# A change to a kernel

A Trainium2 kernel in raw Bass. Each change is traced through the code before it is run; then its result is given, and at the end why.

## The inputs

From the reference program:

~~~python
D_MODEL = 1024
BATCH = 1
SEQ = 256
DEPTH = 2
N_EVEN = (DEPTH + 1) // 2
N_ODD = DEPTH // 2
A_WIDTH = D_MODEL // 2
A_HEADS = 4
A_HEAD_DIM = A_WIDTH // A_HEADS
MLSTM_CHUNK = 128
CONV_WIDTH = 5
B_WIDTH = D_MODEL - A_WIDTH
B_GROUPS = 4
B_GROUP_DIM = B_WIDTH // B_GROUPS
SGU_CHUNK = 128
AB_IN = 4 * A_WIDTH + 4 * A_HEADS + 2 * B_WIDTH
C_HEADS = 16
C_NOPE = 64
C_ROPE = 32
C_V = 64
Q_LORA = 384
KV_LORA = 256
C_IN = Q_LORA + KV_LORA + C_ROPE
ROPE_BASE = 10000.0
Q_BLOCK = 128
D_FF = 4 * D_MODEL
EPS = 1e-6
DEPTH_2 = 1
N_HEADS = 16
HEAD_DIM = D_MODEL // N_HEADS
N_MIXERS = 2
CHUNK = 64
LEFT_CHUNKS = 8
BAND = (LEFT_CHUNKS + 1) * CHUNK
REL_CLIP = 128
N_REL = (CHUNK - 1) + REL_CLIP + 1
D_FF_2 = int(math.ceil(D_MODEL * 8 / 3 / 256) * 256)
N_A_LAYERS = (DEPTH_2 + N_MIXERS - 1) // N_MIXERS
RMS_EPS = 1e-6
_drawn_inputs = setup_inputs
def setup_inputs(seed=0):
    out = dict(first_inputs(seed))
    for name, value in second_inputs(seed + 1).items():
        if name != "x":
            out[name + "_2"] = value
    return out
def setup_inputs(seed=0):
    import zlib
    import numpy as np
    out = dict(_drawn_inputs(seed))
    spreads = {}
    factors = {'ab_norm': 2.903,
     'ab_head_g': 7.141,
     'ab_v_g': 7.022,
     'ab_bs': 7.614,
     'c_norm': 8.0,
     'c_q_g': 8.0,
     'c_kv_g': 8.0,
     'g_pre_mix_2': 3.263,
     'g_post_mix_2': 3.514,
     'g_pre_ffn_2': 3.67,
     'g_post_ffn_2': 4.847}
    for name, (base, spread) in spreads.items():
        noise = np.random.default_rng([zlib.crc32(name.encode()), seed]).standard_normal(out[name].shape)
        drawn = base * np.exp(spread * noise) if base else spread * noise
        out[name] = __import__('jax').numpy.asarray(drawn.astype(out[name].dtype))
    for name, factor in factors.items():
        out[name] = (out[name] * factor).astype(out[name].dtype)
    return out
~~~

## The kernel

This version passes the check below. Parts that the changes do not touch are left out, as marked.

~~~python
import math
from contextlib import ExitStack
import concourse.bass as bass
import numpy as np
from concourse import mybir
F32 = mybir.dt.float32
F32R = mybir.dt.float32r
I32 = mybir.dt.int32
ALU = mybir.AluOpType
ACT = mybir.ActivationFunctionType
AX = mybir.AxisListType
P = 128
D = 1024
KB = D // P
S = 256
TB = S // P
PIECE = 2048
RING = 3
# ... lines 19 to 23 left out
C_H, C_NOPE, C_ROPE, C_V = 16, 64, 32, 64
C_QK = C_NOPE + C_ROPE
HALF = C_ROPE // 2
Q_LORA, KV_LORA = 384, 256
C_IN = Q_LORA + KV_LORA + C_ROPE
CH = 256
D_FF = 4096
FC = D_FF // CH
# ... lines 32 to 35 left out
QUAD = 32
ROWS = QUAD + A_H
D_FF2 = 2816
GC = D_FF2 // CH
P_QK, P_VA, P_VB, P_U, P_OA, P_AOUT = 0, 4, 6, 8, 10, 12
P_FFN0 = 16
P_CIN = P_FFN0 + 2 * FC
P_UQ = P_CIN + 3
P_UKV = P_UQ + 3
P_COUT = P_UKV + 2
P_FFN1 = P_COUT + 4
P_V2 = P_FFN1 + 2 * FC
P_QK2 = P_V2 + 4
P_O2 = P_QK2 + 8
P_GLU = P_O2 + 4
# ... lines 51 to 59 stand in the diff
       "ffn_norm": 29, "g_pre_mix_2": 45, "g_pre_ffn_2": 53, "final_norm": 61, "ab_conv": 69}
VECS = 69 + TAPS * KB
JOBS = {}
for _name, _n, _w in [("ab0", 1, D), ("ab1", 1, D), ("vb", 8, 128), ("ha", 8, 128), ("ffn00", 1, D), ("ffn01", 1, D),
                      ("c0", 1, D), ("c1", 1, D), ("cq0", 1, Q_LORA), ("ckv0", 1, KV_LORA),
                      ("cq1", 1, Q_LORA), ("ckv1", 1, KV_LORA), ("ffn10", 1, D),
                      ("ffn11", 1, D), ("fin0", 1, D), ("fin1", 1, D), ("pre0", 1, D), ("pre1", 1, D),
                      ("pm0", 1, D), ("pm1", 1, D), ("glu0", 1, D), ("glu1", 1, D), ("pf0", 1, D), ("pf1", 1, D)]:
    JOBS[_name] = (sum(v[1] for v in JOBS.values()), _n, _w)
JOB_AT = {name: i for i, name in enumerate(JOBS)}
# ... lines 70 to 73 left out
X_AT = {"ffn0": 0, "c": 4, "ffn1": 8, "fin": 12, "pre": 16, "glu": 20, "out": 24}
XN_AT = {T_AMIX: 0, T_LAT: 2}
ACC_AT = (0, 3, 6, 9, 12, 13)
PAIRS = {t: (2, 3, 0, 1) if t == T_AMIX else tuple(range(T_BANKS[t])) for t in range(len(T_BANKS))}
# ... lines 78 to 83 left out
def build(nc, d, out):
    ctx = ExitStack()
    with ctx:
        def sb(name, shape, dt=F32):
            return ctx.enter_context(nc.sbuf_tensor(name, shape, dt))
        def sem(name):
            return ctx.enter_context(nc.semaphore(name))
        psum = ctx.enter_context(nc.psum_tensor("psum", [P, 8, 512], F32))
        raw = sb("raw", [P, RING, PIECE])
        w_hi = sb("w_hi", [P, RING, PIECE], F32R)
        w_lo = sb("w_lo", [P, RING, PIECE], F32R)
        x = sb("x", [P, TB, D])
        xn = sb("xn", [P, TB, D])
        h_hi = sb("h_hi", [P, KB, S], F32R)
        h_lo = sb("h_lo", [P, KB, S], F32R)
        junk = sb("junk", [P, D])
# ... lines 100 to 103 left out
        ident = sb("ident", [P, P])
# ... lines 105 to 107 left out
        mone = sb("mone", [P, 1])
        ones = sb("ones", [P, P])
        diag = sb("diag", [P, TB, P])
        r_row = sb("r_row", [P, S])
        gain2 = sb("gain2", [P, KB])
        r_both = sb("r_both", [P, TB])
        n_stat = sum(v[1] for v in JOBS.values())
        ssq = sb("ssq", [P, n_stat])
        msq = sb("msq", [P, n_stat])
# ... lines 117 to 122 stand in the diff
        ang2 = sb("ang2", [P, 2, TB, HALF])
        trig = sb("trig", [P, 2, TB, HALF])
        rel_t = sb("rel_t", [H2, N_REL])
        rel_ext = sb("rel_ext", [H2, EXT])
# ... lines 127 to 176 left out
        def gate_groups(q, padded):
            if padded is None:
                return gw_raw[:, :, :].rearrange("p k (d e) -> p k d e", d=2)[:, :, :, q * A_H:(q + 1) * A_H]
            at = (1 - q) * 2 * QUAD
            return padded[:, :, at:at + 2 * QUAD].rearrange("p k (d c) -> p k d c", d=2)[:, :, :, 0:A_H]
        cc = Carve()
        q_tok = cc(TB, C_H * C_QK)
        kfT = cc(C_H, S)
        qfT = cc(C_H, S)
        v_tok = cc(TB, D)
        prob = cc(3, 2 * S)
        krr = cc(TB, C_QK)
        krs = cc(TB, C_ROPE)
        krT = cc(S)
# ... lines 191 to 216 left out
        piece_used = sem("piece_used")
# ... lines 218 to 244 left out
        rstd_ready = sem("rstd_ready")
        x_ready = sem("x_ready")
        xn_ready = sem("xn_ready")
        turned = sem("turned")
        h_hi_ready = sem("h_hi_ready")
        h_lo_ready = sem("h_lo_ready")
# ... lines 251 to 282 left out
        cin_half = sem("cin_half")
# ... lines 284 to 290 left out
        krr_ready = sem("krr_ready")
        krr_turned = sem("krr_turned")
        krT_ready = sem("krT_ready")
        kfT_rope = sem("kfT_rope")
        krr_zero = sem("krr_zero")
        evac_k = sem("evac_k")
        evac_k2 = sem("evac_k2")
        evac_vc = sem("evac_vc")
        evac_vc1 = sem("evac_vc1")
        evac_q = sem("evac_q")
# ... lines 301 to 306 stand in the diff
        evac_qk2 = sem("evac_qk2")
        evac_v2 = sem("evac_v2")
        bias_ready = sem("bias_ready")
        w_in = d["ab_w_in"][0].rearrange("(k p) n -> p k n", p=P)
        w_uv0 = 4 * A_W + 4 * A_H
        def rows_of(w, k0, k1):
            return w.rearrange("(k p) n -> p k n", p=P)[:, k0:k1, :]
# ... lines 314 to 319 left out
        for first, c0 in ((P_VA, 1024), (P_OA, 1536), (P_U, w_uv0), (P_VB, w_uv0 + B_W)):
            for j in range(2):
                half = 1 - j if first == P_OA else j
# ... lines 323 to 327 left out
        for j, (k0, k1) in enumerate(((0, 3), (3, 6), (6, 8))):
# ... lines 329 to 343 left out
        def part(t, n, a):
            w = width(n)
            return t[:, n % RING, 0:w].rearrange("p (a b) -> p a b", a=a)
# ... lines 347 to 355 left out
        def t_base(t):
            return sum(T_BANKS[:t])
        def turned_base(t):
            return sum(T_BANKS[s] for s in range(t) if s not in DIRECT)
# ... lines 360 to 363 left out
        def bank(b, n=1):
            return psum[:, b:b + n, :].rearrange("p b c -> p (b c)")
# ... lines 366 to 368 left out
        def gain(t, k):
            if t == T_AB:
                return col("ab_norm", k)
            if t == T_AMIX:
                return col("ab_head_g", k) if k < 4 else None
            if t == T_FFN0:
                return col("ffn_norm", k)
            if t == T_C:
                return col("c_norm", k)
            if t == T_LAT:
                return col("c_q_g", k) if k < 3 else col("c_kv_g", k - 3)
            if t == T_FFN1:
                return col("ffn_norm", 8 + k)
            if t == T_2:
                return gain2[:, k:k + 1]
            if t == T_GLU:
                return col("g_pre_ffn_2", k)
            return None
# ... lines 387 to 399 left out
        def _(sp):
# ... lines 401 to 435 left out
            sp.dma_start(halves[:, 0:KB // 2, :], SRC[P_QK][:, 0:KB // 2, :]).then_inc(first_half, 16)
            sp.dma_start(halves[:, KB // 2:, :], SRC[P_QK][:, KB // 2:, :]).then_inc(arrived[0], 16)
# ... lines 438 to 464 left out
            for tb in range(TB):
                for half in range(2):
                    cs = slice(half * 512, (half + 1) * 512)
                    sp.wait_ge(x_ready, X_AT["out"] + 2 * tb + half + 1)
# ... lines 469 to 471 left out
        def _(pool):
            steps = [0]
            def step(ins):
                steps[0] += 1
                ins.then_inc(pool_step, 1)
                pool.wait_ge(pool_step, steps[0])
# ... lines 478 to 486 left out
            def rms(name):
# ... lines 488 to 494 left out
                pool.tensor_tensor(rstd[:, c0:c0 + n], msq[:, c0:c0 + n], power, ALU.pow)\
                    .then_inc(rstd_ready, 1)
# ... lines 497 to 535 left out
            pool.wait_ge(rstd_ready, JOB_AT["vb"] + 1)
            pool.wait_ge(vg_loaded, 16)
            step(pool.tensor_tensor(groups, groups,
                                    rstd[:, c0:c0 + 8].unsqueeze(2).to_broadcast([P, 8, 128]), ALU.mult))
            pool.tensor_tensor(vb[:, :, :], vb[:, :, :], vg_row.unsqueeze(1).to_broadcast([P, TB, B_W]),
                               ALU.mult).then_inc(vbn_ready, 1)
            rms("ha")
            pool.wait_ge(rel_built, 1)
# ... lines 544 to 549 stand in the diff
            for name in ("ffn10", "ffn11", "fin0", "fin1", "pre0", "pre1"):
                if name == "ffn10":
                    pool.wait_ge(at_pv[0], C_H)
                    pool.wait_ge(rel_stored, 16)
# ... lines 554 to 564 left out
        def _(act):
            steps = [0]
            def step(ins):
                steps[0] += 1
                ins.then_inc(act_step, 1)
                act.wait_ge(act_step, steps[0])
            def hi(n):
                if n >= PIECES:
                    return
                act.wait_ge(arrived[n % RING], 16 * (n // RING + 1))
                if n >= RING:
                    act.wait_ge(piece_used, n - RING + 1)
                for dst, src in zip(views(n, w_hi, False), views(n, raw, True)):
                    ins = act.activation(dst, src, ACT.Copy)
                ins.then_inc(hi_ready, 1)
            def hi_quarter(n, c):
                if c == 0:
                    act.wait_ge(arrived[n % RING], 16 * (n // RING + 1))
                    act.wait_ge(piece_used, n - RING + 1)
# ... lines 584 to 587 left out
            def hi_loop(n0, i):
                slot = n0 % RING
                act.wait_ge(arrived[slot], 16 * (n0 // RING + 1) + 32 * i)
                act.wait_ge(piece_used, n0 - RING + 1 + 6 * i)
                act.activation(w_hi[:, slot, :], raw[:, slot, :], ACT.Copy).then_inc(hi_ready, 1)
            def turn(t, *part_of):
                part_of = part_of or (None,)
                for at, q in list(enumerate(PAIRS[t]))[slice(*part_of)]:
                    act.wait_ge(turned, turned_base(t) + at + 1)
                    if t == T_FFN0 and q == PAIRS[T_AMIX][3]:
                        act.wait_ge(piece_used, P_AOUT + 4)
                    for k in range(2 * q, min(2 * q + 2, T_BLOCKS[t])):
                        g = gain(t, k)
                        ins = act.activation(h_hi[:, k, :], bank(4 + q)[:, (k % 2) * S:(k % 2 + 1) * S], ACT.Copy,
                                             scale=1.0 if g is None else g)
                    ins.then_inc(h_hi_ready, 1)
            def mix_hi(t, q, pv, b):
                act.wait_ge(pv, 4 * q + 4)
                act.activation(mix_part(t, q, h_hi, g_hi), bank(b), ACT.Copy).then_inc(h_hi_ready, 1)
# ... lines 607 to 617 left out
            def row_out(n, b):
                act.wait_ge(row_spread, n + 1)
                act.activation(r_row[:, :], bank(b)[:, 0:S], ACT.Copy).then_inc(row_ready, 1)
            def rs(name, i=0):
                c = JOBS[name][0] + i
                return rstd[:, c:c + 1]
# ... lines 624 to 626 left out
            act.activation(cols[:, 0:KB], bank(0)[:, 0:KB], ACT.Copy).then_inc(cols_ready, 1)
            act.wait_ge(cols_ready, 1)
            for c in range(2):
# ... lines 630 to 632 left out
                act.activation(w_hi[:, 0, cs], raw[:, 0, cs], ACT.Copy).then_inc((hi_half, hi_ready)[c], 1)
# ... lines 634 to 646 left out
            act.activation(cols[:, KB:], bank(3)[:, KB:VECS], ACT.Copy).then_inc(cols_ready, 1)
# ... lines 648 to 669 left out
            act.wait_ge(rstd_ready, JOB_AT["ab1"] + 1)
# ... lines 671 to 674 left out
            act.wait_ge(piece_used, P_VA + 2)
            for tb in range(TB):
                act.activation(v_ext[:, tb, :, 0:A_D], bank(4 + tb).rearrange("p (h e) -> p h e", h=A_H), ACT.Copy,
                               scale=rs(f"ab{tb}"))\
# ... lines 679 to 682 left out
            act.activation(a_col[:, :, :], tc[:, 0], ACT.Copy).then_inc(gcols_ready, 1)
            act.activation(e_col[:, :, :], tc[:, 1], ACT.Exp, scale=-1.0).then_inc(gcols_ready, 1)
            act.wait_ge(gcols_ready, 2)
            def decay_of(u):
# ... lines 687 to 689 left out
                at = back * QUAD + h
# ... lines 691 to 696 left out
            act.wait_ge(piece_used, P_VB + 2)
# ... lines 698 to 706 left out
            act.wait_ge(piece_used, P_U + 2)
# ... lines 708 to 713 left out
            act.wait_ge(piece_used, P_OA + 2)
            for tb in range(TB):
                act.activation(oa[:, tb, :], bank(tb), ACT.Sigmoid, scale=rs(f"ab{tb}")).then_inc(evac_oa, 1)
# ... lines 717 to 723 left out
            def ffn(first, hb, t, jobs, x_at):
# ... lines 725 to 727 left out
                def hidden(c, r, n_w1):
                    act.wait_ge(piece_used, n_w1 + 1)
# ... lines 730 to 750 left out
            ffn(P_FFN0, 0, T_FFN0, ("ffn00", "ffn01"), X_AT["ffn0"])
            turn(T_C)
            hi(P_CIN + RING - 1)
            squares_x(("c0", "c1"), X_AT["c"], (3, 4))
# ... lines 755 to 793 stand in the diff
                    act.wait_ge(at_pt[0], h - 2)
                for qb in range(2):
                    ins = act.activation(prob[:, h % 3, qb * S:(qb + 1) * S], bank(h % 2)[:, qb * S:(qb + 1) * S],
                                         ACT.Exp, bias=nmax[:, qb, h:h + 1], accum_out=psm[:, qb, h:h + 1])
                ins.then_inc(at_exp[0], 1)
            def copy_pc(h):
                act.wait_ge(at_pt[0], h + 1)
                if h >= 4:
                    act.wait_ge(at_pv[0], h - 3)
                act.activation(probT_of(h), bank(2 + h % 2), ACT.Copy).then_inc(at_ptsb[0], 1)
# ... lines 804 to 809 stand in the diff
                    hi_quarter(P_COUT + 1 + (i - 2) // 4, (i - 2) % 4)
                if i % 4 == 3 and i >= 7:
                    mix_hi(T_CMIX, (i - 7) // 4, at_pv[0], 4 + (i - 7) // 4)
            mix_hi(T_CMIX, 3, at_pv[0], 7)
            for j in range(3):
                hi(P_COUT + j + RING)
            ffn(P_FFN1, FC, T_FFN1, ("ffn10", "ffn11"), X_AT["ffn1"])
# ... lines 817 to 821 left out
            for n in range(2):
                if n == 1:
                    row_out(1, 5)
                act.wait_ge(piece_used, P_V2 + 2 * n + 2)
                act.wait_ge(r_both_ready, 1)
                for tb in range(TB):
                    act.activation(v2[:, tb, n * 512:(n + 1) * 512], bank(2 * n + tb), ACT.Copy,
                                   scale=r_both[:, tb:tb + 1]).then_inc(evac_v2, 1)
# ... lines 830 to 832 left out
            def copy_pt(h):
# ... lines 834 to 836 left out
                act.activation(probT_of(h)[:, 0:3 * P], bank(4 + h % 2)[:, 0:3 * P], ACT.Copy).then_inc(at_ptsb[1], 1)
# ... lines 838 to 872 left out
            def squares_acc(stage, last, tb, job, pre):
                if tb == 0:
                    act.wait_ge(acc_part, ACC_AT[stage] + 1)
                else:
                    act.wait_ge(piece_used, last + 1)
# ... lines 878 to 889 left out
            def glu_hi(c, r):
                act.wait_ge(mul_out, hb + c + 1)
                act.activation(g_hi[:, r, :], g_mul[:, r, :], ACT.Copy).then_inc(g_hi_ready, 1)
# ... lines 893 to 916 left out
        def _(dve):
            steps = [0]
            def step(ins):
                steps[0] += 1
                ins.then_inc(dve_step, 1)
                dve.wait_ge(dve_step, steps[0])
            def lo(n):
                if n >= PIECES:
                    return
                dve.wait_ge(hi_ready, n + 1)
                for dst, src, high in zip(views(n, w_lo, False), views(n, raw, True), views(n, w_hi, False)):
                    ins = dve.tensor_tensor(dst, src, high, ALU.subtract)
                ins.then_inc(lo_ready, 1)
            def lo_quarter(n, c):
                if c == 0:
                    dve.wait_ge(hi_ready, n + 1)
                cs = slice(c * width(n) // 4, (c + 1) * width(n) // 4)
                ins = dve.tensor_tensor(w_lo[:, n % RING, cs], raw[:, n % RING, cs], w_hi[:, n % RING, cs],
                                        ALU.subtract)
                if c == 3:
                    ins.then_inc(lo_ready, 1)
# ... lines 938 to 942 left out
            def turn(t, *part_of):
                part_of = part_of or (None,)
                for at, q in list(enumerate(PAIRS[t]))[slice(*part_of)]:
                    dve.wait_ge(h_hi_ready, t_base(t) + at + 1)
                    for k in range(2 * q, min(2 * q + 2, T_BLOCKS[t])):
                        g = gain(t, k)
                        ins = dve.scalar_tensor_tensor(
                            out=h_lo[:, k, :], in0=bank(4 + q)[:, (k % 2) * S:(k % 2 + 1) * S],
                            scalar=1.0 if g is None else g, in1=h_hi[:, k, :], op0=ALU.mult, op1=ALU.subtract)
                    ins.then_inc(h_lo_ready, 1)
            def rs(name, i=0):
                c = JOBS[name][0] + i
                return rstd[:, c:c + 1]
            def rs_wait(name):
                dve.wait_ge(rstd_ready, JOB_AT[name] + 1)
            def residual(stage, last, tb, half, jobs=None):
                if jobs and half == 0:
                    rs_wait(jobs[tb])
                if tb == 1 and half == 1:
                    dve.wait_ge(piece_used, last + 1)
                else:
                    dve.wait_ge(acc_part, ACC_AT[stage] + 2 * half + tb + 1)
# ... lines 965 to 1034 left out
            def qk_out(j):
                dve.wait_ge(piece_used, P_QK + j + 1)
# ... lines 1037 to 1078 left out
            def unit_out(u):
# ... lines 1080 to 1082 left out
                at = back * QUAD + h
# ... lines 1084 to 1134 left out
            c1 = JOBS["ha"][0]
            dve.tensor_reduce(ssq[:, c1:c1 + 8], sq_g, AX.X, ALU.add).then_inc(ss_dve, 1)
# ... lines 1137 to 1140 left out
            for tb in range(TB):
                dve.tensor_tensor(xn[:, tb, 0:A_W], hsum[:, tb, :], oa[:, tb, :], ALU.mult).then_inc(xn_ready, 1)
# ... lines 1143 to 1169 left out
            def ffn(first, hb, t_next, jobs, stage):
# ... lines 1171 to 1195 left out
                        chunk(3 * i + j, j, i)
                for j in range(3):
                    chunk(3 * (rounds - 1) + j, j, rounds - 1)
# ... lines 1199 to 1205 stand in the diff
                dve.tensor_tensor(t[1], second, sin, ALU.mult)
                dve.tensor_tensor(t[2], first, sin, ALU.mult)
                step(dve.tensor_tensor(t[3], second, cos, ALU.mult))
# ... lines 1209 to 1230 stand in the diff
            for tb in range(TB):
# ... lines 1232 to 1253 stand in the diff
                    .then_inc(h_lo_ready, 1)
            def head_max(h):
                dve.wait_ge(at_s[0], h + 1)
                dve.tensor_reduce(nmax[:, :, h], bank(h % 2).rearrange("p (q k) -> p q k", q=2), AX.X, ALU.max,
                                  negate=True).then_inc(at_max[0], 1)
            def normalise(h, layer, sums, inv, parts):
                dve.wait_ge(at_exp[layer], h + 1)
                step(dve.reciprocal(inv[:, :, h:h + 1], sums[:, :, h:h + 1]))
                for qb, part in enumerate(parts):
                    ins = dve.tensor_scalar(part, part, inv[:, qb, h:h + 1], None, ALU.mult)
                ins.then_inc(at_norm[layer], 1)
# ... lines 1265 to 1273 stand in the diff
                    mix_lo(T_CMIX, (i - 8) // 4, 4 + (i - 8) // 4)
            mix_lo(T_CMIX, 3, 7)
            for j in range(2):
                lo(P_COUT + j + RING)
            seam(2, P_COUT + 3, T_FFN1)
            ffn(P_FFN1, FC, T_2, ("ffn10", "ffn11"), 3)
            lo(P_V2 + RING - 1)
# ... lines 1281 to 1288 left out
            c0, c1 = JOBS["fin0"][0], JOBS["pre0"][0]
# ... lines 1290 to 1308 left out
            for j in range(8):
# ... lines 1310 to 1312 left out
                dve.wait_ge(piece_used, P_QK2 + j + 1)
# ... lines 1314 to 1352 left out
            def glu_scale(c, r, n_gate):
                dve.wait_ge(piece_used, n_gate + 1)
# ... lines 1355 to 1357 left out
            def glu_mul(c, r, n_up):
                dve.wait_ge(act_out, hb + c + 1)
                dve.wait_ge(piece_used, n_up + 1)
                dve.tensor_tensor(g_mul[:, r, :], g_act[:, r, :], bank(5 + 2 * r), ALU.mult).then_inc(mul_out, 1)
            def glu_lo(c, r):
                dve.wait_ge(g_hi_ready, hb + c + 1)
                dve.tensor_tensor(g_lo[:, r, :], g_mul[:, r, :], g_hi[:, r, :], ALU.subtract).then_inc(g_lo_ready, 1)
# ... lines 1365 to 1392 left out
        def _(pe):
            def product(dst, stat, mov, first, last, shared=False):
                pe.matmul(dst, stat[0], mov[0], start=first, stop=False, skip_group_check=shared)
                pe.matmul(dst, stat[0], mov[1], start=False, stop=False, skip_group_check=shared)
                return pe.matmul(dst, stat[1], mov[0], start=False, stop=last, skip_group_check=shared)
            def h_block(k, tb=None, t=None):
                if tb is None:
                    return h_hi[:, k, :], h_lo[:, k, :]
                if t == T_2MIX:
                    at = (k % 2) * S + tb * P
                    return [mix_part(t, k // 2, a, b)[:, at:at + P] for a, b in ((h_hi, g_hi), (h_lo, g_lo))]
                return h_hi[:, k, tb * P:(tb + 1) * P], h_lo[:, k, tb * P:(tb + 1) * P]
            def split(n):
                pe.wait_ge(lo_ready, n + 1)
            def turn_x(x_at, tb, g, count):
                pe.wait_ge(x_ready, x_at + count)
                for k in range(4 * g, 4 * g + 4):
                    at = (k % 2) * S + tb * P
                    ins = pe.transpose(bank(4 + k // 2)[:, at:at + P], x[:, tb, k * P:(k + 1) * P], ident[:, :])
                    if tb == TB - 1 and k % 2:
                        ins.then_inc(turned, 1)
            def turn_late(x_at):
                turn_x(x_at, 0, 1, 3)
                turn_x(x_at, 1, 1, 4)
            def turn(t, parts=None):
                n = T_BLOCKS[t]
                if parts is None:
                    parts = [(tb, 0, n, tb + 1) for tb in range(TB)]
                for tb, k0, k1, count in parts:
                    if t == T_AB:
                        pe.wait_ge(x_loaded[tb], 16)
                    elif count is None:
                        pe.wait_ge(sgu_read, 2)
                    else:
                        pe.wait_ge(xn_ready, XN_AT[t] + count)
                    for k in range(k0, k1):
                        at = (k % 2) * S + tb * P
                        ins = pe.transpose(bank(4 + k // 2)[:, at:at + P],
                                           (x if t == T_AB else xn)[:, tb, k * P:(k + 1) * P], ident[:, :])
                        if tb == TB - 1 and (k % 2 or k == n - 1):
                            ins.then_inc(turned, 1)
            def h_wait(t, k):
                pe.wait_ge(h_lo_ready, t_base(t) + PAIRS[t].index(k // 2) + 1)
            def stationary_slice(slot, t, b, i, between=None, first_use=False):
                wh = w_hi[:, slot, :].rearrange("p (k c) -> p k c", k=KB)
                wl = w_lo[:, slot, :].rearrange("p (k c) -> p k c", k=KB)
# ... lines 1439 to 1452 left out
            def stationary_seam(slot, t, b, x_at):
                wh = w_hi[:, slot, :].rearrange("p (k c) -> p k c", k=KB)
                wl = w_lo[:, slot, :].rearrange("p (k c) -> p k c", k=KB)
# ... lines 1456 to 1465 left out
            def moving_slice(first, j, banks, i, t=None, half=None):
                if i == 0:
                    split(first + j)
                wh, wl = part(w_hi, first + j, 4), part(w_lo, first + j, 4)
# ... lines 1470 to 1481 left out
            def out_cols(act_of, n_slot, tb, h, first, last):
                wh = w_hi[:, n_slot, :].rearrange("p (k c) -> p k c", k=2)
                wl = w_lo[:, n_slot, :].rearrange("p (k c) -> p k c", k=2)
# ... lines 1485 to 1512 left out
            def mixed(t, j):
                k0 = 2 * PAIRS[t][j]
                return lambda k, tb: h_block(k0 + k, tb, t)
            def mixed_wait(first, t, j):
                split(first + j)
                h_wait(t, 2 * PAIRS[t][j])
# ... lines 1519 to 1534 left out
            pe.transpose(bank(0)[:, 0:KB], vecs[0:KB, :], ident[0:KB, 0:KB]).then_inc(vecs_turned, 1)
# ... lines 1536 to 1539 left out
            wh = w_hi[:, 0, :].rearrange("p (k c) -> p k c", k=KB)
            wl = w_lo[:, 0, :].rearrange("p (k c) -> p k c", k=KB)
            for g in range(2):
# ... lines 1543 to 1546 left out
                for f in range(2):
                    for k in range(4 * g, 4 * g + 4):
                        if f == 0 and k % 2 == 0:
                            h_wait(T_AB, k)
# ... lines 1551 to 1553 left out
            ins.then_inc(piece_used, 1)
# ... lines 1555 to 1565 left out
            pe.transpose(bank(3)[:, 0:VECS], vecs[:, :], ident[0:VECS, 0:VECS]).then_inc(vecs_turned, 1)
# ... lines 1567 to 1575 left out
            for q, rows in enumerate((a_row, mt_row)):
                for tb in range(TB):
                    at = (2 * q + tb) * ROWS
# ... lines 1579 to 1649 left out
            out_block(mixed(T_AMIX, 0), P_AOUT % RING, 0, True, False).then_inc(piece_used, 1)
# ... lines 1651 to 1654 left out
            def ffn(first, hb, t, x_at, x_next):
# ... lines 1656 to 1674 left out
                        chunk(3 * i + j, j, i)
                n = first + 2 * FC - 1
                split(n)
# ... lines 1678 to 1748 stand in the diff
                        at = i * S + tb * P
# ... lines 1750 to 1759 stand in the diff
                    pe.wait_ge(at_exp[0], h - 1)
                for qb in range(2):
                    ins = pe.matmul(bank(h % 2)[:, qb * S:(qb + 1) * S], qfT[0:C_QK, h, qb * P:(qb + 1) * P],
                                    kfT[0:C_QK, h, :], start=True, stop=True)
                ins.then_inc(at_s[0], 1)
# ... lines 1765 to 1772 stand in the diff
                    for qb in range(2):
                        at = kb * S + qb * P
                        ins = pe.transpose(bank(2 + h % 2)[:, at:at + P],
                                           prob[:, h % 3, qb * S + kb * P:qb * S + (kb + 1) * P], ident[:, :])
                ins.then_inc(at_pt[0], 1)
            def c_pv(h):
                if h % 2 == 0:
                    return
# ... lines 1781 to 1786 stand in the diff
                        rows = slice(C_V * (g % 2), C_V * (g % 2 + 1))
                        ins = pe.matmul(psum[rows, 4 + g // 4, c0:c0 + S], v_tok[:, kb, g * C_V:(g + 1) * C_V],
                                        probT_of(g)[:, kb * S:(kb + 1) * S], start=kb == 0, stop=kb == 1)
                        if kb:
                            ins.then_inc(at_pv[0], 1)
            def pipeline(n, *stages):
                for i in range(n + len(stages) - 1):
# ... lines 1794 to 1799 stand in the diff
            out_seam(mixed(T_CMIX, 3), (P_COUT + 3) % RING, X_AT["ffn1"])
            ffn(P_FFN1, FC, T_FFN1, X_AT["ffn1"], X_AT["fin"])
            for i in range(4):
                moving_slice(P_V2, 0, (0, 1), i, T_2)
                if i == 1:
                    turn_late(X_AT["fin"])
# ... lines 1806 to 1876 left out
            h_wait(T_2MIX, 2)
# ... lines 1878 to 1886 left out
            o2_block(0, 1).then_inc(piece_used, 1)
            mixed_wait(P_O2, T_2MIX, 2)
            o2_block(2, 0)
            o2_block(1, 1).then_inc(piece_used, 1)
            mixed_wait(P_O2, T_2MIX, 3)
            o2_block(3, 0).then_inc(acc_part, 1)
            for j in (2, 3):
                o2_block(j, 1).then_inc(piece_used, 1)
# ... lines 1895 to 1955 left out
~~~

## The check

Each version is built for the chip and then run in the instruction-level simulator with its race detector on. The run must end, and the outputs must be finite and agree with the reference within bounds. A version can fail by a data race, a semaphore race, a deadlock, NaN or inf, wrong values, a read of memory that it has not written, or a refusal by the build. The simulator fills memory that was never written with NaN and refuses most reads of bytes that still belong to an earlier tile.

## Change 1, to the kernel above

~~~diff
--- before.py
+++ after.py
@@ -51,9 +51,12 @@
 PIECES = P_GLU + 3 * GC
 QK_ORDER = (0, 2, 1, 3)
 T_AB, T_AMIX, T_FFN0, T_C, T_LAT, T_CMIX, T_FFN1, T_2, T_2MIX, T_GLU = range(10)
-T_BANKS = [4, 4, 4, 4, 3, 4, 4, 4, 4, 4]
+T_BANKS = [4, 4, 4, 4, 2 * TB + 1, 4, 4, 4, 4, 4]
 DIRECT = (T_CMIX, T_2MIX)
-QF_BANKS = (6, 7, 0, 1, 6, 7, 2, 3)
+QF_BANKS = (0, 1, 6, 7, 6, 7, 6, 7)
+LATENT_Q, LATENT_KV = ((0,), (1, 2)), (3, 4)
+LATENT_AT = ((4, 0), (5, 0), (5, S), (4, S), (6, 0))
+UQ_BANKS = (6, 0, 2)
 OUT2 = (0, 1, 6, 7)
 T_BLOCKS = [8, 8, 8, 8, 5, 8, 8, 8, 8, 8]
 VEC = {"ab_norm": 0, "ab_head_g": 8, "ab_bs": 12, "c_norm": 16, "c_q_g": 24, "c_kv_g": 27,
@@ -117,6 +120,7 @@
         rstd = sb("rstd", [P, n_stat])
         pos_i = sb("pos_i", [P, TB], I32)
         pos_f = sb("pos_f", [P, TB])
+        q_scale = sb("q_scale", [P, TB])
         freq = sb("freq", [P, HALF])
         ang = sb("ang", [P, TB, HALF])
         turns = sb("turns", [P, TB, HALF])
@@ -301,6 +305,10 @@
         q_roped = sem("q_roped")
         qf_turned = sem("qf_turned")
         qf_ready = sem("qf_ready")
+        qf_even = sem("qf_even")
+        q_scaled = sem("q_scaled")
+        latent_read = sem("latent_read")
+        k_made = sem("k_made")
         at_s, at_max, at_exp, at_norm, at_pt, at_ptsb, at_pv = [
             [sem(f"{n}{i}") for i in range(2)]
             for n in ("scores", "maxed", "exped", "normed", "pturned", "pcopied", "pv")]
@@ -544,6 +552,11 @@
             pool.dma_start(rel_dram.ap(), rel_ext[:, :]).then_inc(rel_stored, 16)
             for name in ("ffn00", "ffn01", "c0", "c1", "cq0", "ckv0", "cq1", "ckv1"):
                 rms(name)
+            for tb in range(TB):
+                cq, c = JOBS[f"cq{tb}"][0], JOBS[f"c{tb}"][0]
+                pool.wait_ge(rstd_ready, JOB_AT[f"cq{tb}"] + 1)
+                pool.tensor_scalar(q_scale[:, tb:tb + 1], rstd[:, cq:cq + 1], float(C_QK) ** -0.5, rstd[:, c:c + 1],
+                                   ALU.mult, ALU.mult).then_inc(q_scaled, 1)
             pool.wait_ge(krT_ready, 1)
             pool.tensor_copy(kfT[C_NOPE:C_QK, 0:C_H, :],
                              krT[C_NOPE:C_QK, :].unsqueeze(1).to_broadcast([C_ROPE, C_H, S])).then_inc(kfT_rope, 1)
@@ -755,39 +768,64 @@
             act.wait_ge(rstd_ready, JOB_AT["c1"] + 1)
             for j in range(2):
                 hi(P_CIN + j + RING)
-            for tb in range(TB):
-                if tb == 0:
-                    act.wait_ge(cin_half, 1)
-                else:
-                    act.wait_ge(piece_used, P_CIN + 3)
+            def squares_latent(tb):
+                act.wait_ge(xn_ready, XN_AT[T_LAT] + tb + 1)
                 for name, c0, w in (("cq", 0, Q_LORA), ("ckv", Q_LORA, KV_LORA)):
                     squares(bank(2 * tb, 2)[:, c0:c0 + w], JOBS[f"{name}{tb}"][0], rs(f"c{tb}"))
-            turn(T_LAT)
+            def turn_latent_q(tb):
+                for n, ks in enumerate(LATENT_Q):
+                    act.wait_ge(turned, turned_base(T_LAT) + 2 * tb + n + 1)
+                    for k in ks:
+                        b, at = LATENT_AT[k]
+                        ins = act.activation(h_hi[:, k, tb * P:(tb + 1) * P],
+                                             bank(b)[:, at + tb * P:at + (tb + 1) * P], ACT.Copy,
+                                             scale=gain(T_LAT, k))
+                    ins.then_inc(h_hi_ready, 1)
+            def turn_latent_kv():
+                act.wait_ge(turned, turned_base(T_LAT + 1))
+                for k in LATENT_KV:
+                    b, at = LATENT_AT[k]
+                    ins = act.activation(h_hi[:, k, :], bank(b)[:, at:at + S], ACT.Copy, scale=gain(T_LAT, k))
+                ins.then_inc(h_hi_ready, 1)
+            turn_latent_q(0)
+            squares_latent(0)
+            turn_latent_q(1)
+            squares_latent(1)
             hi(P_CIN + 2 + RING)
-            for j in range(3):
+            def q_out(j):
                 act.wait_ge(piece_used, P_UQ + j + 1)
+                act.wait_ge(q_scaled, 2)
                 for tb in range(TB):
-                    ins = act.activation(q_tok[:, tb, j * 512:(j + 1) * 512], bank(2 * j + tb), ACT.Copy,
-                                         scale=float(C_QK) ** -0.5)
+                    ins = act.activation(q_tok[:, tb, j * 512:(j + 1) * 512], bank(UQ_BANKS[j] + tb), ACT.Copy,
+                                         scale=q_scale[:, tb:tb + 1])
                 ins.then_inc(evac_q, 1)
-                if j == 0:
-                    act.wait_ge(krr_turned, 1)
-                    act.activation(krT[C_NOPE:C_QK, :], psum[C_NOPE:C_QK, 7, 0:S], ACT.Copy).then_inc(krT_ready, 1)
+            q_out(0)
+            hi(P_UQ + RING)
+            act.wait_ge(krr_turned, 1)
+            act.activation(krT[C_NOPE:C_QK, :], psum[C_NOPE:C_QK, 7, 0:S], ACT.Copy).then_inc(krT_ready, 1)
+            turn_latent_kv()
+            for j in range(1, 3):
+                q_out(j)
                 hi(P_UQ + j + RING)
-            for j in range(2):
-                act.wait_ge(piece_used, P_UKV + j + 1)
+            def k_out(j):
+                act.wait_ge(k_made, j + 1)
                 act.activation(kfT[0:C_NOPE, 8 * j:8 * j + 8:2, :],
                                bank((6, 2)[j], 2)[0:C_NOPE, :].rearrange("p (h t) -> p h t", h=4), ACT.Copy)\
                     .then_inc(evac_k, 1)
-            act.wait_ge(evac_q, 3)
-            for half in range(TB):
-                ins = act.activation(v_tok[:, half, 512:], bank(4 + half), ACT.Copy)
-            ins.then_inc(evac_vc1, 1)
-            for n in range(1, 8, 2):
+            def qf_out(n):
                 act.wait_ge(qf_turned, n + 1)
                 act.activation(qfT[0:C_QK, 2 * n:2 * n + 2, :],
                                bank(QF_BANKS[n])[0:C_QK, :].rearrange("p (h t) -> p h t", h=2), ACT.Copy)\
                     .then_inc(qf_ready, 1)
+            k_out(0)
+            act.activation(junk[:, 512:513], mone[:, 0:1], ACT.Exp)
+            k_out(1)
+            qf_out(1)
+            qf_out(3)
+            act.wait_ge(piece_used, P_UKV + 2)
+            for half in range(TB):
+                ins = act.activation(v_tok[:, half, 512:], bank(4 + half), ACT.Copy)
+            ins.then_inc(evac_vc1, 1)
             def exp_c(h):
                 act.wait_ge(at_max[0], h + 1)
                 if h >= 3:
@@ -804,6 +842,8 @@
             for i in range(C_H + 2):
                 if i < C_H:
                     exp_c(i)
+                if i in (1, 2):
+                    qf_out(2 * i + 3)
                 if i >= 2:
                     copy_pc(i - 2)
                 if 2 <= i < 10:
@@ -1199,7 +1239,7 @@
                 seam(stage, first + 2 * FC - 1, t_next, jobs)
             ffn(P_FFN0, 0, T_C, ("ffn00", "ffn01"), 1)
             dve.memset(krr[:, :, 0:C_NOPE], 0.0).then_inc(krr_zero, 1)
-            for j in range(-1, 2):
+            for j in range(-1, 1):
                 lo(P_CIN + j + RING)
             def rope(first, second, out_lo, out_hi, cos, sin, t):
                 dve.tensor_tensor(t[0], first, cos, ALU.mult)
@@ -1209,22 +1249,44 @@
                 dve.tensor_tensor(out_lo, t[0], t[1], ALU.subtract)
                 return dve.tensor_tensor(out_hi, t[2], t[3], ALU.add)
             kr = psum[:, :, :].rearrange("p (t b) c -> p t (b c)", b=2)[:, 0:TB, Q_LORA + KV_LORA:C_IN]
+            def turn_latent_q(tb):
+                for n, ks in enumerate(LATENT_Q):
+                    dve.wait_ge(h_hi_ready, t_base(T_LAT) + 2 * tb + n + 1)
+                    for k in ks:
+                        b, at = LATENT_AT[k]
+                        ins = dve.scalar_tensor_tensor(
+                            out=h_lo[:, k, tb * P:(tb + 1) * P], in0=bank(b)[:, at + tb * P:at + (tb + 1) * P],
+                            scalar=gain(T_LAT, k), in1=h_hi[:, k, tb * P:(tb + 1) * P], op0=ALU.mult,
+                            op1=ALU.subtract)
+                    ins.then_inc(h_lo_ready, 1)
+            def turn_latent_kv():
+                dve.wait_ge(h_hi_ready, t_base(T_LAT + 1))
+                for k in LATENT_KV:
+                    b, at = LATENT_AT[k]
+                    ins = dve.scalar_tensor_tensor(
+                        out=h_lo[:, k, :], in0=bank(b)[:, at:at + S],
+                        scalar=gain(T_LAT, k), in1=h_hi[:, k, :], op0=ALU.mult, op1=ALU.subtract)
+                ins.then_inc(h_lo_ready, 1)
+            dve.wait_ge(cin_half, 1)
+            dve.tensor_copy(xn[:, 0, 0:Q_LORA], bank(0)[:, 0:Q_LORA]).then_inc(xn_ready, 1)
+            turn_latent_q(0)
+            dve.wait_ge(piece_used, P_CIN + 3)
+            dve.tensor_copy(xn[:, 1, 0:Q_LORA], bank(2)[:, 0:Q_LORA]).then_inc(xn_ready, 1)
+            turn_latent_q(1)
+            lo(P_CIN + 1 + RING)
             for tb in range(TB):
                 rs_wait(f"ckv{tb}")
-                for name, c0, w in (("cq", 0, Q_LORA), ("ckv", Q_LORA, KV_LORA)):
-                    ins = dve.tensor_scalar(xn[:, tb, c0:c0 + w], bank(2 * tb, 2)[:, c0:c0 + w], rs(f"c{tb}"),
-                                            rs(f"{name}{tb}"), ALU.mult, ALU.mult)
-                ins.then_inc(xn_ready, 1)
-                ins = dve.tensor_scalar(krs[:, tb, :], kr[:, tb, :], rs(f"c{tb}"), None, ALU.mult)
-            step(ins)
+                dve.tensor_scalar(xn[:, tb, Q_LORA:Q_LORA + KV_LORA], bank(2 * tb, 2)[:, Q_LORA:Q_LORA + KV_LORA],
+                                  rs(f"c{tb}"), rs(f"ckv{tb}"), ALU.mult, ALU.mult).then_inc(xn_ready, 1)
+                dve.tensor_scalar(krs[:, tb, :], kr[:, tb, :], rs(f"c{tb}"), None, ALU.mult).then_inc(latent_read, 1)
+            dve.wait_ge(latent_read, 2)
             dve.wait_ge(trig_ready, 1)
             rope(krs[:, :, 0:HALF], krs[:, :, HALF:], krr[:, :, C_NOPE:C_NOPE + HALF], krr[:, :, C_NOPE + HALF:],
                  trig[:, 0], trig[:, 1], rk).then_inc(krr_ready, 1)
-            turn(T_LAT)
             lo(P_CIN + 2 + RING)
-            for j in range(2):
-                lo(P_UQ + j + RING)
-            dve.wait_ge(turned, turned_base(T_LAT) + 3)
+            lo(P_UQ + RING)
+            turn_latent_kv()
+            lo(P_UQ + 1 + RING)
             qv = q_tok[:, :, :].rearrange("p t (h e) -> p t h e", h=C_H)
             cs = [trig[:, i].unsqueeze(2).to_broadcast([P, TB, C_H, HALF]) for i in range(2)]
             dve.wait_ge(evac_q, 3)
@@ -1232,22 +1294,25 @@
                 rope(qv[:, tb, :, C_NOPE:C_NOPE + HALF], qv[:, tb, :, C_NOPE + HALF:],
                      qv[:, tb, :, C_NOPE:C_NOPE + HALF], qv[:, tb, :, C_NOPE + HALF:],
                      cs[0][:, tb], cs[1][:, tb], [t[:, tb] for t in rp]).then_inc(q_roped, 1)
-            for j in range(2):
-                if j == 0:
-                    dve.wait_ge(piece_used, P_UKV + j + 1)
-                    for half in range(TB):
-                        ins = dve.tensor_copy(v_tok[:, half, j * 512:(j + 1) * 512], bank((0, 4)[j] + half))
-                    ins.then_inc(evac_vc, 1)
+            def k_out(j):
                 dve.wait_ge(evac_k, j + 1)
                 dve.tensor_copy(kfT[0:C_NOPE, 8 * j + 1:8 * j + 8:2, :],
                                 bank((6, 2)[j], 2)[C_NOPE:P, :].rearrange("p (h t) -> p h t", h=4)).then_inc(evac_k2, 1)
-                if j == 0:
-                    lo(P_UQ + 2 + RING)
-            for n in range(0, 8, 2):
+            def qf_out(n):
                 dve.wait_ge(qf_turned, n + 1)
                 dve.tensor_copy(qfT[0:C_QK, 2 * n:2 * n + 2, :],
                                 bank(QF_BANKS[n])[0:C_QK, :].rearrange("p (h t) -> p h t", h=2))\
-                    .then_inc(evac_k2, 1)
+                    .then_inc(qf_even, 1)
+            dve.wait_ge(piece_used, P_UKV + 1)
+            for half in range(TB):
+                ins = dve.tensor_copy(v_tok[:, half, 0:512], bank(half))
+            ins.then_inc(evac_vc, 1)
+            k_out(0)
+            qf_out(0)
+            lo_quarter(P_COUT, 0)
+            k_out(1)
+            qf_out(2)
+            lo_quarter(P_COUT, 1)
             def mix_lo(t, q, b):
                 dve.wait_ge(h_hi_ready, t_base(t) + q + 1)
                 dve.tensor_tensor(mix_part(t, q, h_lo, g_lo), bank(b), mix_part(t, q, h_hi, g_hi), ALU.subtract)\
@@ -1265,9 +1330,13 @@
             for i in range(C_H + 1):
                 if i < C_H:
                     head_max(i)
+                if i in (5, 6):
+                    lo_quarter(P_COUT, i - 3)
                 if i >= 1:
                     h = i - 1
                     normalise(h, 0, psm, pinv, [prob[:, h % 3, qb * S:(qb + 1) * S] for qb in range(2)])
+                if i in (1, 2):
+                    qf_out(2 * i + 2)
                 if 7 <= i < 15:
                     lo_quarter(P_COUT + 1 + (i - 7) // 4, (i - 7) % 4)
                 if i % 4 == 0 and i >= 8:
@@ -1678,71 +1747,68 @@
                 pe.wait_ge(g_lo_ready, hb + FC)
                 out_seam(hidden_of((FC - 1) % 3), n % RING, x_next)
             ffn(P_FFN0, 0, T_FFN0, X_AT["ffn0"], X_AT["c"])
-            for j, (k0, k1) in enumerate(((0, 3), (3, 6), (6, 8))):
-                n = P_CIN + j
-                split(n)
+            def turn_latent(tb, k0, k1):
+                pe.wait_ge(xn_ready, XN_AT[T_LAT] + (2 if k0 else 0) + tb + 1)
+                for k in range(k0, k1):
+                    b, at = LATENT_AT[k]
+                    ins = pe.transpose(bank(b)[:, at + tb * P:at + (tb + 1) * P], xn[:, tb, k * P:(k + 1) * P],
+                                       ident[:, :])
+                    if k in (0, 2) or tb == TB - 1 and k == k1 - 1:
+                        ins.then_inc(turned, 1)
+            def latent_wait(n):
+                pe.wait_ge(h_lo_ready, t_base(T_LAT) + n + 1)
+            def latent_in(j, tb):
+                n, (k0, k1) = P_CIN + j, ((0, 3), (3, 6), (6, 8))[j]
                 wh, wl = part(w_hi, n, k1 - k0), part(w_lo, n, k1 - k0)
-                for tb in range(TB):
-                    for k in range(k0, k1):
-                        if tb == 0:
-                            h_wait(T_C, k)
-                        for c0, c1 in ((0, 512), (512, C_IN)):
-                            ins = product(bank(2 * tb, 2)[:, c0:c1], h_block(k, tb),
-                                          (wh[:, k - k0, c0:c1], wl[:, k - k0, c0:c1]), k == 0, k == KB - 1)
-                    if j == 0 and tb == 0:
-                        turn_late(X_AT["c"])
-                    if j == 2 and tb == 0:
-                        ins.then_inc(cin_half, 1)
-                ins.then_inc(piece_used, 1)
-            turn(T_LAT)
+                for k in range(k0, k1):
+                    if j == 2 and tb == 1 and k == k0:
+                        turn_latent(0, 0, 3)
+                    if tb == 0:
+                        h_wait(T_C, k)
+                    for c0, c1 in ((0, 512), (512, C_IN)):
+                        ins = product(bank(2 * tb, 2)[:, c0:c1], h_block(k, tb),
+                                      (wh[:, k - k0, c0:c1], wl[:, k - k0, c0:c1]), k == 0, k == KB - 1)
+                return ins
+            split(P_CIN)
+            latent_in(0, 0)
+            turn_late(X_AT["c"])
+            latent_in(0, 1).then_inc(piece_used, 1)
+            split(P_CIN + 1)
+            latent_in(1, 0)
+            split(P_CIN + 2)
+            latent_in(2, 0).then_inc(cin_half, 1)
+            for j in (1, 2):
+                latent_in(j, 1).then_inc(piece_used, 1)
             for j in range(3):
                 n = P_UQ + j
                 split(n)
                 wh, wl = part(w_hi, n, 3), part(w_lo, n, 3)
+                if j:
+                    pe.wait_ge(latent_read, j)
                 for tb in range(TB):
+                    if j == 1 and tb == 1:
+                        pe.wait_ge(krr_ready, 1)
+                        pe.wait_ge(krr_zero, 1)
+                        pe.wait_ge(evac_q, 1)
+                        for t in range(TB):
+                            ins = pe.transpose(psum[0:C_QK, 7, t * P:(t + 1) * P], krr[:, t, :], ident[:, :])
+                        ins.then_inc(krr_turned, 1)
+                        turn_latent(0, 3, 5)
+                        turn_latent(1, 3, 5)
+                    if j == 0 and tb == 1:
+                        turn_latent(1, 0, 3)
                     for k in range(3):
-                        if j == 0 and tb == 0:
-                            h_wait(T_LAT, k)
-                        ins = product(bank(2 * j + tb), h_block(k, tb), (wh[:, k, :], wl[:, k, :]), k == 0, k == 2)
+                        if j == 0 and k < 2:
+                            latent_wait(2 * tb + k)
+                        ins = product(bank(UQ_BANKS[j] + tb), h_block(k, tb), (wh[:, k, :], wl[:, k, :]),
+                                      k == 0, k == 2)
                 ins.then_inc(piece_used, 1)
-                if j == 0:
-                    pe.wait_ge(krr_ready, 1)
-                    pe.wait_ge(krr_zero, 1)
-                    for tb in range(TB):
-                        ins = pe.transpose(psum[0:C_QK, 7, tb * P:(tb + 1) * P], krr[:, tb, :], ident[:, :])
-                    ins.then_inc(krr_turned, 1)
-            h_wait(T_LAT, 4)
-            pe.wait_ge(krT_ready, 1)
-            for j in range(2):
-                n = P_UKV + j
-                split(n)
-                wh, wl = part(w_hi, n, 2), part(w_lo, n, 2)
-                pe.wait_ge(evac_q, j + 1)
-                for pair in range(4):
-                    hs = slice(pair * P, (pair + 1) * P)
-                    for k in range(2):
-                        product(bank((6, 2)[j], 2)[:, pair * S:(pair + 1) * S],
-                                (wh[:, k, hs], wl[:, k, hs]), h_block(3 + k), k == 0, k == 1)
-                if j == 1:
-                    pe.wait_ge(evac_q, 3)
-                for tb in range(TB):
-                    for k in range(2):
-                        ins = product(bank((0, 4)[j] + tb), h_block(3 + k, tb), (wh[:, k, 512:], wl[:, k, 512:]),
-                                      k == 0, k == 1)
-                ins.then_inc(piece_used, 1)
-            pe.wait_ge(q_roped, 2)
-            pe.wait_ge(evac_k2, 1)
-            pe.wait_ge(evac_vc, 1)
             def qf_wait(n):
                 if n % 2:
                     pe.wait_ge(qf_ready, n // 2 + 1)
                 else:
-                    pe.wait_ge(evac_k2, 2 + n // 2 + 1)
-            for n in range(8):
-                if n in (4, 5):
-                    qf_wait(n - 4)
-                if n == 6:
-                    pe.wait_ge(evac_k2, 2)
+                    pe.wait_ge(qf_even, n // 2 + 1)
+            def qf_turn(n):
                 for i in range(2):
                     h = 2 * n + i
                     for tb in range(TB):
@@ -1750,10 +1816,37 @@
                         ins = pe.transpose(bank(QF_BANKS[n])[0:C_QK, at:at + P],
                                            q_tok[:, tb, h * C_QK:(h + 1) * C_QK], ident[:, :])
                 ins.then_inc(qf_turned, 1)
+            latent_wait(2 * TB)
+            pe.wait_ge(krT_ready, 1)
+            for j in range(2):
+                n = P_UKV + j
+                split(n)
+                wh, wl = part(w_hi, n, 2), part(w_lo, n, 2)
+                pe.wait_ge(evac_q, 2 + j)
+                for pair in range(4):
+                    hs = slice(pair * P, (pair + 1) * P)
+                    for k in range(2):
+                        ins = product(bank((6, 2)[j], 2)[:, pair * S:(pair + 1) * S],
+                                      (wh[:, k, hs], wl[:, k, hs]), h_block(3 + k), k == 0, k == 1)
+                ins.then_inc(k_made, 1)
+                if j == 1:
+                    pe.wait_ge(q_roped, 2)
+                    pe.wait_ge(evac_vc, 1)
+                    qf_turn(0)
+                    qf_turn(1)
+                for tb in range(TB):
+                    if j == 1 and tb == 1:
+                        pe.wait_ge(evac_k2, 1)
+                        qf_turn(2)
+                        qf_turn(3)
+                    for k in range(2):
+                        ins = product(bank((0, 4)[j] + tb), h_block(3 + k, tb), (wh[:, k, 512:], wl[:, k, 512:]),
+                                      k == 0, k == 1)
+                ins.then_inc(piece_used, 1)
             pe.wait_ge(kfT_rope, 1)
             def c_scores(h):
                 if h < 2:
-                    qf_wait(2 + h)
+                    qf_wait(h)
                 if h % 2 == 0:
                     qf_wait(h // 2)
                 if h >= 2:
@@ -1765,8 +1858,7 @@
             def c_turn(h):
                 pe.wait_ge(at_norm[0], h + 1)
                 if h == 0:
-                    qf_wait(6)
-                    qf_wait(7)
+                    pe.wait_ge(evac_k2, 2)
                 if h >= 2:
                     pe.wait_ge(at_ptsb[0], h - 1)
                 for kb in range(2):
@@ -1781,6 +1873,9 @@
                 pe.wait_ge(at_ptsb[0], h + 1)
                 if h == 1:
                     pe.wait_ge(evac_vc1, 1)
+                if h == 9:
+                    qf_wait(6)
+                    qf_wait(7)
                 c0 = (h // 2 % 2) * S
                 for kb in range(2):
                     for g in (h - 1, h):
@@ -1794,6 +1889,12 @@
                     for lag, stage in enumerate(stages):
                         if stage and 0 <= i - lag < n:
                             stage(i - lag)
+                    c_late(i)
+            def c_late(h):
+                if h in (1, 2):
+                    for n in (2 * h + 2, 2 * h + 3):
+                        qf_wait(n - 2)
+                        qf_turn(n)
             pipeline(C_H, c_scores, None, c_turn, c_pv)
             out_product(P_COUT, T_CMIX, range(3))
             mixed_wait(P_COUT, T_CMIX, 3)
~~~

### Trace

1. Inventory by hunk.
- Constants: `T_BANKS[T_LAT]` 3 → 5, new `QF_BANKS`, `LATENT_Q/KV/AT`, `UQ_BANKS = (6, 0, 2)`.
- New tile `q_scale`; new semaphores `qf_even`, `q_scaled`, `latent_read`, `k_made`.
- Pool: `q_scale` from `rstd`.
- ACT: squares after `xn_ready`, latent turns split in q (per tb) and kv, `q_out`, `k_out`, `qf_out`, an Exp into `junk[:, 512:513]`; `qf_out(5)`, `qf_out(7)` inside the head loop.
- DVE: raw q copies to `xn`, split turns, `latent_read`, `qf_out`, `P_COUT` split by quarters.
- PE: C_IN reordered, transposes interleaved with UQ, `qf_turn` interleaved with UKV, `c_late` inside `pipeline`.

2. Turn counts. `turned` rises on k = 0 and k = 2 for each tb (4) and on k = 4 of tb 1 (1): 5. `h_hi_ready` and `h_lo_ready` each rise 2+2+1 = 5. The bases are sums of `T_BANKS`, so `turned_base(T_LAT)` = 16 and the kv wait is 21; later bases shift by the same 2. `xn_ready`: copies give 3 and 4, kv scalings 5 and 6; `XN_AT[T_LAT] + (2 if k0 else 0) + tb + 1` gives 3, 4, 5, 6.

3. C_IN on PE. Order: (0,0), (0,1), (1,0), (2,0) with `cin_half`, then (1,1), (2,1). Pieces `P_CIN..+2` occupy three slots at once, and RING is 3. `hi(P_CIN+3)` needs `P_CIN + 1` used, given after (0,1); `hi(P_CIN+4)` needs (1,1), which waits on nothing from later ACT work. At k = 6 of (2,1) PE waits `xn_ready` 3: DVE's copy needs `cin_half`, already issued, and `lo(P_CIN+3)` before it needs only (0,1). No cycle here.

4. Do transposes into banks 4 and 5 meet readers? By (2,0) `h_wait(T_C, k)` covered all k, so T_C's readers are done. tb 0 puts k = 0 in bank 4, then k = 1, 2 in bank 5 and signals per bank. DVE reads a bank only after `h_hi_ready` for that group. Before tb 1 rewrites them, UQ's tb 0 ran `latent_wait(0)` and `latent_wait(1)`, the `h_lo_ready` of both groups. Transposes target other banks than the open accumulation in 2/3.

5. Overwrites of `h_hi[:, 0:3, 0:P]` while C_IN still uses T_C blocks? The remaining products read k = 6, 7; reads of k = 0..5 precede the signalling transposes. The Trainium skill's TensorE page says matmuls start and complete in program order, so `turned` implies those reads finished.

6. Banks 0..3. DVE copies q of bank 0, then ACT squares banks 0, 1 after `xn_ready` 3. DVE returns only after `rs_wait(f"ckv{tb}")`, which follows those squares through Pool. UQ j = 1 writes 0, 1 after `latent_read` 1; j = 2 writes 2, 3 after 2. The increment is on the krs read, DVE's last of that tb. The removed `step(ins)` is replaced by `dve.wait_ge(latent_read, 2)` before rope.

7. Values. Raw q goes through gain and UQ, then is scaled per token by `rstd_cq * rstd_c * C_QK**-0.5`. Old code multiplied the latent by the same two scales; a per-row scale commutes with the product. Pool waits `rstd_ready` for cq before reading; c precedes it. ACT waits `q_scaled` 2 and its ckv1 squares come before `q_out(0)`, so Pool can reach it.

8. UQ banks. j = 0 uses 6, 7. In j = 1, tb = 1 PE waits `evac_q` 1 before krr goes to bank 7 and kv to `(4, S)`, `(6, 0)`. Bank 4's q readers passed `latent_wait(3)`. ACT after `q_out(0)`: `hi(P_UQ+3)`, krT copy, kv turn, `q_out(1)`. PE's krr wait needs DVE rope, which needs ckv1 statistics and no UQ result. `lo(P_UQ)+RING` on DVE waits an `hi` after `q_out(0)`, which has its piece. Progress holds. The removed DVE wait on `turned` is implied by the kv wait on `h_hi_ready`, whose ACT producer waited 21.

9. UKV. `latent_wait(4)` and `krT_ready` free 6, 7 and bank 4; `evac_q` 2 frees 0, 1; `evac_q` 3 frees 2, 3. `qf_turn(0)`, `(1)` into 0, 1 follow `evac_vc`; `(2)`, `(3)` into 6, 7 follow `evac_k2` 1, and DVE's `k_out` itself follows `evac_k`. V's second half uses 4, 5, no longer UQ banks, so the dropped `evac_q` wait there has no object. ACT order k0, k1, qf1, qf3, v; DVE order v, k0, qf0, quarter, k1, qf2: each waits only on earlier PE work.

10. Head loop. `c_scores(0)` and `(1)` wait `qf_wait(0)`, `(1)`, freeing banks 0, 1. Scores 8 reads the second k half; `c_turn(0)` waited `evac_k2` 2, also freeing banks 2, 3. i = 1: `c_late` waits qf 2, 3, turns 4, 5. DVE i = 1 takes 4, ACT i = 1 takes 5. i = 2: PE runs scores 2, turn 0, then waits qf 4, 5 and turns 6, 7; ACT's `qf_out(7)` precedes `copy_pc(0)`, but PE needs no copy yet. At h = 9 PV first enters bank 6, after `qf_wait(6)` and `(7)`. Heads 8..15 wait `qf_wait(h // 2)`.

11. Does `P_COUT` miss a quarter? `P_UQ + 2 + RING` equals `P_COUT`; quarters 0, 1 before the loop, 2, 3 at i = 5, 6, then `P_COUT+1` from i = 7. Increment order is kept.

12. `c_late(i)` sits in `pipeline`. Whether the second attention calls `pipeline` too is in left-out lines; it cannot be decided. If so, the waits would be already met, and extra transposes would go to banks 6, 7. No verdict rests on this.

13. Operands: `q_scale` is a `[P, 1]` ACT scale; Pool touches SBUF only; the junk Exp reads `mone`, with earlier constants. The added tile holds 8 bytes per partition.

14. Nothing printed fails. The riskiest access is the tb 1 transposes back into banks 4 and 5, closed by `latent_wait(2 * tb + k)`; the residual doubt is `c_late` in a possible second use. A pass is expected.

Verdict before the run: it passes the check (chance of passing: 77 in 100).

### Result

The version passed the check.

## Why change 1 passed

A near version failed with a data race:

~~~text
PsumBankConflict: PSUM bank conflict (core 0): Activation READ(psum) and the earlier PE WRITE(psum) both use PSUM bank 4, partitions 0-31, and nothing orders them: the earlier instruction is PE instruction #1869 and engine Activation is only synchronized with PE instructions through #1868.
Prior Instruction I-4237 :  PE Matmult out=[dt.float32@psum_set+2304:[[4096, 128], [1, 128]]] in=[dt.float32@ident_set:[[128, 128], [1, 128]], dt.float32@xn_set+128:[[2048, 128], [1, 128]]] start_tensor_calc=True stop_tensor_calc=True is_transpose=True tile_size=(128, 128) tile_position=(0, 0)  update:S[turned]++1
[cut]
~~~

From that version to this one (the hunks that bear on the fault; 3 others are left out):

~~~diff
--- before.py
+++ after.py
@@ -52,8 +52,9 @@
 QK_ORDER = (0, 2, 1, 3)
 T_AB, T_AMIX, T_FFN0, T_C, T_LAT, T_CMIX, T_FFN1, T_2, T_2MIX, T_GLU = range(10)
-T_BANKS = [4, 4, 4, 4, TB * (Q_LORA // P) + 1, 4, 4, 4, 4, 4]
+T_BANKS = [4, 4, 4, 4, 2 * TB + 1, 4, 4, 4, 4, 4]
 DIRECT = (T_CMIX, T_2MIX)
 QF_BANKS = (0, 1, 6, 7, 6, 7, 6, 7)
-QK_LAT, KV_LAT = Q_LORA // P, KV_LORA // P
+LATENT_Q, LATENT_KV = ((0,), (1, 2)), (3, 4)
+LATENT_AT = ((4, 0), (5, 0), (5, S), (4, S), (6, 0))
 UQ_BANKS = (6, 0, 2)
 OUT2 = (0, 1, 6, 7)
@@ -773,14 +774,17 @@
                     squares(bank(2 * tb, 2)[:, c0:c0 + w], JOBS[f"{name}{tb}"][0], rs(f"c{tb}"))
             def turn_latent_q(tb):
-                for k in range(QK_LAT):
-                    act.wait_ge(turned, turned_base(T_LAT) + tb * QK_LAT + k + 1)
-                    at = (k % 2) * S + tb * P
-                    act.activation(h_hi[:, k, tb * P:(tb + 1) * P], bank(4 + k // 2)[:, at:at + P], ACT.Copy,
-                                   scale=gain(T_LAT, k)).then_inc(h_hi_ready, 1)
+                for n, ks in enumerate(LATENT_Q):
+                    act.wait_ge(turned, turned_base(T_LAT) + 2 * tb + n + 1)
+                    for k in ks:
+                        b, at = LATENT_AT[k]
+                        ins = act.activation(h_hi[:, k, tb * P:(tb + 1) * P],
+                                             bank(b)[:, at + tb * P:at + (tb + 1) * P], ACT.Copy,
+                                             scale=gain(T_LAT, k))
+                    ins.then_inc(h_hi_ready, 1)
             def turn_latent_kv():
                 act.wait_ge(turned, turned_base(T_LAT + 1))
-                for k in range(QK_LAT, QK_LAT + KV_LAT):
-                    ins = act.activation(h_hi[:, k, :], bank(4 + k // 2)[:, (k % 2) * S:(k % 2 + 1) * S], ACT.Copy,
-                                         scale=gain(T_LAT, k))
+                for k in LATENT_KV:
+                    b, at = LATENT_AT[k]
+                    ins = act.activation(h_hi[:, k, :], bank(b)[:, at:at + S], ACT.Copy, scale=gain(T_LAT, k))
                 ins.then_inc(h_hi_ready, 1)
             turn_latent_q(0)
@@ -1247,16 +1251,19 @@
             kr = psum[:, :, :].rearrange("p (t b) c -> p t (b c)", b=2)[:, 0:TB, Q_LORA + KV_LORA:C_IN]
             def turn_latent_q(tb):
-                for k in range(QK_LAT):
-                    dve.wait_ge(h_hi_ready, t_base(T_LAT) + tb * QK_LAT + k + 1)
-                    at = (k % 2) * S + tb * P
-                    dve.scalar_tensor_tensor(
-                        out=h_lo[:, k, tb * P:(tb + 1) * P], in0=bank(4 + k // 2)[:, at:at + P],
-                        scalar=gain(T_LAT, k), in1=h_hi[:, k, tb * P:(tb + 1) * P], op0=ALU.mult,
-                        op1=ALU.subtract).then_inc(h_lo_ready, 1)
+                for n, ks in enumerate(LATENT_Q):
+                    dve.wait_ge(h_hi_ready, t_base(T_LAT) + 2 * tb + n + 1)
+                    for k in ks:
+                        b, at = LATENT_AT[k]
+                        ins = dve.scalar_tensor_tensor(
+                            out=h_lo[:, k, tb * P:(tb + 1) * P], in0=bank(b)[:, at + tb * P:at + (tb + 1) * P],
+                            scalar=gain(T_LAT, k), in1=h_hi[:, k, tb * P:(tb + 1) * P], op0=ALU.mult,
+                            op1=ALU.subtract)
+                    ins.then_inc(h_lo_ready, 1)
             def turn_latent_kv():
                 dve.wait_ge(h_hi_ready, t_base(T_LAT + 1))
-                for k in range(QK_LAT, QK_LAT + KV_LAT):
+                for k in LATENT_KV:
+                    b, at = LATENT_AT[k]
                     ins = dve.scalar_tensor_tensor(
-                        out=h_lo[:, k, :], in0=bank(4 + k // 2)[:, (k % 2) * S:(k % 2 + 1) * S],
+                        out=h_lo[:, k, :], in0=bank(b)[:, at:at + S],
                         scalar=gain(T_LAT, k), in1=h_hi[:, k, :], op0=ALU.mult, op1=ALU.subtract)
                 ins.then_inc(h_lo_ready, 1)
@@ -1744,7 +1751,8 @@
                 pe.wait_ge(xn_ready, XN_AT[T_LAT] + (2 if k0 else 0) + tb + 1)
                 for k in range(k0, k1):
-                    at = (k % 2) * S + tb * P
-                    ins = pe.transpose(bank(4 + k // 2)[:, at:at + P], xn[:, tb, k * P:(k + 1) * P], ident[:, :])
-                    if k0 == 0 or tb == TB - 1 and k == k1 - 1:
+                    b, at = LATENT_AT[k]
+                    ins = pe.transpose(bank(b)[:, at + tb * P:at + (tb + 1) * P], xn[:, tb, k * P:(k + 1) * P],
+                                       ident[:, :])
+                    if k in (0, 2) or tb == TB - 1 and k == k1 - 1:
                         ins.then_inc(turned, 1)
             def latent_wait(n):
~~~

The riskiest place is the first latent turn: PE transposes blocks k = 0, 1, 2 while ACT and DVE already read the earlier ones.

In the near version every q block (k = 0, 1, 2) raised `turned`, and `bank(4 + k // 2)` put k = 0 and k = 1 in bank 4. The message names the pair. The PE write at `psum_set+2304` is 4·512 + 256, bank 4 at column S, reading `xn_set+128`: block k = 1 of tb 0. ACT was synchronised only through the PE instruction before it, likely the k = 0 transpose, so its bank 4 read and that write were unordered. Different columns do not help: the skill's PSUM page has two engines on one bank and quadrant collide at disjoint columns too.

Here `LATENT_AT = ((4, 0), (5, 0), (5, S), (4, S), (6, 0))` leaves k = 0 as the only q block in bank 4 and puts k = 1, 2 in bank 5. `if k in (0, 2) or tb == TB - 1 and k == k1 - 1` signals when a bank's last transpose is done, and ACT waits on `2 * tb + n + 1`. DVE follows ACT through `h_hi_ready`, so those two do not share a bank at once either. Bank 4 is written again, for tb 1, only after `latent_wait(0)` and `latent_wait(1)`, and for k = 3 after `latent_wait(3)`.

On a chip. No chip run of this version is shown, and a pass in the simulator leaves that open.

The trace in hindsight. Step 4 decided it: k = 0 in bank 4, k = 1, 2 in bank 5, "signals per bank"; that is the line the near version lacked. Step 14 ranked the rewrite for tb 1 above it, a neighbouring risk also closed by step 4. One clause of step 9 is too narrow: not each of those steps "waits only on earlier PE work", since DVE's `k_out` also waits on ACT's `evac_k` and its `lo_quarter` on ACT's `hi_ready`; ACT issues both without waiting on those DVE steps, so progress still holds. 

Recounted: `turned` 4 + 1 = 5; bases 16 and 21; `xn_ready` targets 3, 4, 5, 6; `P_UQ + 2 + RING` = `P_COUT`; `q_scale` 8 bytes.

Step 12 rested on left-out lines and said so; the pass shows no simulator failure from it but not whether `pipeline` has a second use. Step 13's "earlier constants" for `mone` also rests on lines not printed; the pass settles that read.

To carry over. When a change lets readers start on part of a group of PSUM transposes, map each block to its bank and check that the semaphore rises only after the last write to that bank, or that a later write to it waits for those readers, since disjoint columns of one bank and quadrant still conflict.
